# A change to a kernel

A Trainium2 kernel in raw Bass. Each change is traced through the code before it is run; then its result is given, and at the end why.

## The inputs

From the reference program:

~~~python
D_MODEL = 1024
BATCH = 1
SEQ = 128
DEPTH = 2
DEC_BATCH = 1
DEC_SEQ = 128
PAST_LEN = 128
GRID_W = 64
HEAD_DIM = 64
A_HEADS = 6
A_KV_HEADS = 2
A_GROUP = A_HEADS // A_KV_HEADS
WINDOW = 128
B_HEADS = 4
B_DK = 64
B_DV = 64
CHUNK = 64
F_BIAS = 3.0
C_HEADS = 6
C_Q_RANK = 256
C_KV_RANK = 128
C_NOPE = 64
C_ROPE = 32
C_QK = C_NOPE + C_ROPE
C_V = 64
A_Q = A_HEADS * HEAD_DIM
A_KV = A_KV_HEADS * HEAD_DIM
B_QK = B_HEADS * B_DK
B_V = B_HEADS * B_DV
C_OUT = C_HEADS * C_V
D_MIX = A_Q + B_V + C_OUT
IN_SIZES = (A_Q, A_KV, A_KV, B_QK, B_QK, B_V, B_V, 4 * B_HEADS, C_Q_RANK, C_KV_RANK, C_ROPE)
IN_SPLITS = tuple(sum(IN_SIZES[:i + 1]) for i in range(len(IN_SIZES) - 1))
D_IN = sum(IN_SIZES)
D_FF = 2816
N_EXPERTS = 8
TOP_K = 2
D_FF_EXPERT = 3584
N_DENSE = (DEPTH + 1) // 2
N_MOE = DEPTH // 2
Q_BLOCK = 128
ROPE_THETA = 10000.0
EPS = 1e-6
NEG_INF = -1e30
kernel_name = 'hybrid_diffusion_swa_mlstm_mla_step'
~~~

The reference program's inputs, by name, type and shape:

~~~text
x_prompt: float32 [1, 128, 1024]
x_sample: float32 [1, 128, 1024]
c: float32 [1, 1024]
cache_swa_k: float32 [1, 2, 128, 2, 64]
cache_swa_v: float32 [1, 2, 128, 2, 64]
cache_mla_ckv: float32 [1, 2, 128, 128]
cache_mla_krope: float32 [1, 2, 128, 32]
state_mlstm_C: float32 [1, 2, 2, 4, 64, 64]
state_mlstm_n: float32 [1, 2, 2, 4, 64]
state_mlstm_m: float32 [1, 2, 2, 4]
c_ctx: float32 [1024]
ada_w: float32 [2, 1024, 6144]
ada_b: float32 [2, 6144]
norm1_g: float32 [2, 1024]
norm2_g: float32 [2, 1024]
w_in: float32 [2, 1024, 2096]
a_qn_g: float32 [2, 64]
a_kn_g: float32 [2, 64]
a_sink: float32 [2, 6]
b_gate_b: float32 [2, 16]
b_hn_g: float32 [2, 64]
c_qa_g: float32 [2, 256]
c_kva_g: float32 [2, 128]
c_wuq: float32 [2, 256, 576]
c_wukv: float32 [2, 128, 768]
c_qn_g: float32 [2, 96]
c_kn_g: float32 [2, 96]
w_out: float32 [2, 1024, 1024]
ffn_w1: float32 [1, 1024, 2816]
ffn_w3: float32 [1, 1024, 2816]
ffn_w2: float32 [1, 2816, 1024]
moe_router: float32 [1, 1024, 8]
moe_w1: float32 [1, 8, 1024, 3584]
moe_w3: float32 [1, 8, 1024, 3584]
moe_w2: float32 [1, 8, 3584, 1024]
~~~

## The kernel

This version passes the check below. Parts that the changes do not touch are left out, as marked.

~~~python
import concourse.bass as bass
from concourse import mybir
from contextlib import ExitStack
import numpy as np
D = 1024
TOK = 128
DEPTH = 2
KD = D // 128
HD = 64
A_H, A_KV, A_G = 6, 2, 3
B_H = 4
C_H, C_NOPE, C_ROPE, C_V = 6, 64, 32, 64
# ... lines 13 to 16 left out
D_FF, N_EXP, D_FFE = 2816, 8, 3584
# ... lines 18 to 21 left out
N_FF = D_FF // FF
FE = 512
N_FE = D_FFE // FE
SLOT, N_SLOT = 2048, 7
PER_EXPERT = 6 * N_FE
# ... lines 27 to 65 left out
def build_program(nc, I, O):
# ... lines 67 to 69 left out
    with ctx:
# ... lines 71 to 76 left out
        xr = sb("xr", [128, 2, D])
# ... lines 78 to 102 left out
        places = arena[:, N_PARTS:N_PARTS + 6 * TOK].rearrange("p (a s t) -> p a s t", a=3, s=2)
# ... lines 104 to 106 left out
        n_pass = sb("n_pass", [128, 1], i32)
        PS = ctx.enter_context(nc.psum_tensor("PS", [128, 8, 512], f32))
        def K(name, rows=128):
            return cst[0:rows, CONST[name][0]:CONST[name][1]]
# ... lines 111 to 116 left out
        def bank(b, n=512, parts=128, a=0):
            return PS[0:parts, b, a:a + n]
        def banks(b, n, parts=128):
            return PS[0:parts, :, :].rearrange("p b n -> p (b n)")[:, b * 512:b * 512 + n]
        ident = K("ident")
        PICK = K("pick", 8).rearrange("p (c t) -> p c t", c=8)
        SQ, QK, QKT, VC = 0, 1728, 3456, 5760
        V1, KW, KS, NUM, H8 = QKT + 512, QKT + 772, QKT + 1284, QKT + 1540, VC
        SIG, BSQ = QK + 1024, QK + 1280
        ST = 1024
        xn_flat = xnT[:, :, :].rearrange("p k t -> p (k t)")
# ... lines 128 to 133 stand in the diff
        def w_lo(i, n_lo):
            a = SLOT * (N_HI + i % n_lo)
            return parts[:, a:a + SLOT]
        a_hi = parts[:, 5 * SLOT:6 * SLOT].rearrange("p (k t) -> p k t", k=KD)
        a_lo = parts[:, 6 * SLOT:7 * SLOT].rearrange("p (k t) -> p k t", k=KD)
        xe_hi = parts[:, 6 * SLOT:6 * SLOT + 1024].rearrange("p (k t) -> p k t", k=KD)
        xe_lo = parts[:, 6 * SLOT + 1024:7 * SLOT].rearrange("p (k t) -> p k t", k=KD)
        t_hi = parts[:, 7 * SLOT:7 * SLOT + 1024].rearrange("p (b c) -> p b c", b=2)
        t_lo = parts[:, 7 * SLOT + 1024:8 * SLOT].rearrange("p (b c) -> p b c", b=2)
        cols = {}
# ... lines 144 to 151 stand in the diff
        MFB = sb("MFB", [8, 2, 3, 128])
        def c_(s, name, n=None):
            a, w = cols[name]
            return SM(s, a, n or w)
        def slot(n, words=SLOT):
            return ring[:, n % N_SLOT, 0:words]
        loads = []
        def add(words, src, **dims):
            n = len(loads)
            loads.append((slot(n, words).rearrange("p (a c) -> p a c", **dims), src))
# ... lines 162 to 165 left out
        for l in range(DEPTH):
            first["ada", l] = len(loads)
            for n in range(12):
                for k in (0, 4):
                    add(2048, rows(I["ada_w"][l], k, k + 4, 512 * n, 512 * n + 512), a=4)
            first["in", l] = len(loads)
            for n in range(5):
                c0, c1 = IN_CUTS[n:n + 2]
                for k in (0, 4):
                    add(4 * (c1 - c0), rows(I["w_in"][l], k, k + 4, c0, c1), a=4)
            first["uq", l] = add(2 * C_H * C_QK, rows(I["c_wuq"][l], 0, 2, 0, C_H * C_QK), a=2)
# ... lines 177 to 190 left out
        W0 = len(loads)
        S0 = first["w1", 0]
        N_SPLIT = 3 * N_FF
# ... lines 194 to 196 left out
        expert_order = []
        for f in range(N_FE):
            expert_order += [("w1", f, 0), ("w1", f, 1), ("w3", f, 0), ("w3", f, 1)]
            if f:
                expert_order += [("w2", f - 1, 0), ("w2", f - 1, 1)]
        expert_order += [("w2", N_FE - 1, 0), ("w2", N_FE - 1, 1)]
        expert_at = {key: j for j, key in enumerate(expert_order)}
        assert len(expert_order) == PER_EXPERT and PER_EXPERT % N_SLOT == 0
        FULL_PER_EXPERT = 16 * PER_EXPERT // N_SLOT
        slot_full = [sem(f"slot_full{i}") for i in range(N_SLOT)]
        slot_used = sem("slot_used")
        hi_ready = sem("hi_ready")
        split_done = sem("split_done")
# ... lines 210 to 215 left out
        names = ["modrow_ready", "mod_T", "mod_ready", "gate_bc", "gate_copied",
                 "ssq_ready", "xr_ready", "xr_T", "xnT_a", "xnT_d", "x_done",
                 "in_mm", "h_ready",
                 "qkA_ready", "TA", "TA_ready", "SA", "nmA", "PA", "PTA", "PTA_a", "PTA_d", "OA", "oA",
                 "cn_ready", "TC", "TC_ready", "C_mm", "C_heads", "C_headsx", "qkC_ready", "TC1", "TC1_a",
                 "TC1_d", "TC2", "TC2_a", "SC", "nmC", "PC", "PTC", "PTC_a", "PTC_d", "OC", "oC",
                 "absf_ready", "log_ready", "lf_ready", "bc_T", "u_ready", "qkB_T", "uT_S", "run_ready", "M_mm",
                 "Earg_ready", "E_ready", "last_mm", "WT_ready", "ws_arg", "ws_ready", "kw_ready", "num_mm",
                 "state_copied", "oB", "o_T", "oT_a", "oT_d", "out_mm",
# ... lines 225 to 231 stand in the diff
        block = ctx.enter_context(nc.Block())
        @block.sync
        def _(sp):
            for n, (dst, src) in enumerate(loads):
                m = n - N_SLOT
                if is_split(m):
                    sp.wait_ge(split_done, m - S0 + 1)
# ... lines 239 to 249 stand in the diff
                        if kind == "w2":
                            r0 = FE * f + 256 * half
                            src = I["moe_w2"][0][bass.ds(e, 1), r0:r0 + 256, :]
                            src = src.rearrange("e (k p) c -> p (e k) c", p=128)
                            dst = dst.rearrange("p (a c) -> p a c", a=2)
                        else:
                            w = I["moe_" + kind][0]
                            src = w[bass.ds(e, 1), 512 * half:512 * half + 512, FE * f:FE * f + FE]
                            src = src.rearrange("e (k p) c -> p (e k) c", p=128)
                            dst = dst.rearrange("p (a c) -> p a c", a=4)
                        if j < N_SLOT:
# ... lines 261 to 266 stand in the diff
                sp.wait_ge(state_out[l], 16 * 3)
        N_FIRST = 5
        N_SMALL = DEPTH * (len(GAIN) + 4 + 2 * 2 * 2 + 1) + 1
        @block.gpsimd
        def _(pool):
            def load(dst, src, s=small_in, **how):
                pool.dma_start(dst, src, **how).then_inc(s, 16)
            load(R(0, 0, 6144, 2), I["ada_b"][0:1, :].broadcast_to([2, 6144]), adab_in[0])
            for l in range(DEPTH):
                for name in GAIN:
                    if name == "m0":
                        src = I["state_mlstm_m"][0:1, l, :, :].rearrange("a d h -> a (d h)")
                    else:
                        src = I[name][l:l + 1, :]
                    load(G(l, name), src.broadcast_to([128, src.shape[1]]))
                load(ctx_k[:, l, :], I["cache_swa_k"][0, l].rearrange("t g d -> t (g d)"))
                load(ctx_v[:, l, :], I["cache_swa_v"][0, l].rearrange("t g d -> t (g d)"))
                load(ctx_ckv[:, l, :], I["cache_mla_ckv"][0, l])
                load(ctx_kr[:, l, :], I["cache_mla_krope"][0, l])
                for par in range(2):
                    for d in range(2):
                        dst = C0n0[64 * par:64 * par + 64, l, d, :, :]
                        load(dst[:, :, 0:HD], I["state_mlstm_C"][0, l, d, par:B_H:2].rearrange("h k v -> k h v"))
                        load(dst[:, :, HD:HD + 1],
# ... lines 291 to 294 left out
            for l in range(DEPTH):
                u = 2 * l
                def store(dst, src, s=out_sem[l], **how):
                    pool.dma_start(dst, src, **how).then_inc(s, 16)
# ... lines 299 to 318 left out
        def _(pe):
            mm, tr = nc.tensor.matmul, nc.tensor.transpose
            def wait(name, v):
                pe.wait_ge(Q[name], v)
            def weights(n):
                pe.wait_ge(slot_full[n % N_SLOT], 16 * (n // N_SLOT + 1))
                return loads[n][0]
            def split_weights(n, n_lo):
                i = n - S0
                pe.wait_ge(split_done, i + 1)
# ... lines 329 to 334 left out
            def T(out, src):
                k = src.shape[0]
                return tr(out, src, ident[0:k, 0:k])
            pe.wait_ge(first_in, 16 * N_FIRST)
            T(bank(0, 2 * KD), crow[:, :])
            T(bank(1, 4 * KD), ngrow[:, :]).then_inc(setup_T, 1)
            pe.wait_ge(c_ready, 1)
            pe.wait_ge(ng_ready, 1)
            def modulation(l):
                n_gate = [0]
                def rows_of(n):
                    if n >= 2:
                        wait("modrow_ready", 12 * l + n - 1)
                    for k in range(KD):
                        w = weights(first["ada", l] + 2 * n + k // 4)
                        last = mm(bank(n % 2, parts=2), cT[:, k:2 * KD:KD], w[:, k % 4, :], start=(k == 0), stop=(k == KD - 1))
                        if k % 4 == 3 and k < 7:
                            last.then_inc(slot_used, 1)
                    last.then_inc(slot_used, 1)
                def spread(n):
                    wait("modrow_ready", 12 * l + n + 1)
                    j, half = n // 2, n % 2
                    row = modrow[:, n % 2, :]
                    if j in (2, 5):
                        for s in range(2):
# ... lines 360 to 362 left out
                            mm(bank(3 + b % 2), PICK[0:2, s, :], row, start=True, stop=True).then_inc(Q["gate_bc"], 1)
# ... lines 364 to 383 left out
            def in_proj(l):
                for n in range(5):
                    c = IN_CUTS[n + 1] - IN_CUTS[n]
                    for s in range(2):
# ... lines 388 to 390 left out
                        for k in range(KD):
# ... lines 392 to 394 left out
                            if s == 1 and k == 3:
                                last.then_inc(slot_used, 1)
                        last.then_inc(Q["in_mm"] if s == 0 else slot_used, 1)
            def scores_softmax_out(l, s, X, qT, kT, v, n_kt):
# ... lines 399 to 407 left out
                wait("P" + X, u + 1)
# ... lines 409 to 451 left out
            def group_B(l, s):
# ... lines 453 to 485 left out
                if s == 0:
# ... lines 487 to 490 left out
                    mm(out[:, :, 4:8], K("row_first"), m16[:, :, 4:8], start=True, stop=True).then_inc(Q["last_mm"], 1)
# ... lines 492 to 512 left out
            def group_C(l, s):
# ... lines 514 to 536 left out
                if s == 1:
                    last.then_inc(slot_used, 1)
# ... lines 539 to 542 left out
                if s == 1:
# ... lines 544 to 547 left out
                    last.then_inc(slot_used, 1)
# ... lines 549 to 575 left out
            def out_proj(l):
# ... lines 577 to 581 left out
                for n in range(2):
                    for s in range(2):
# ... lines 584 to 587 left out
                        for k in range(KD):
# ... lines 589 to 591 left out
                            if s == 1 and k == 3:
                                last.then_inc(slot_used, 1)
                        last.then_inc(Q["out_mm"] if s == 0 else slot_used, 1)
            def dense_ffn():
                def up(kind, f):
                    hi, lo = split_weights(first[kind, f], 2)
                    for s in range(2):
                        if kind == "w1" and f == 0:
                            wait("xs_ready", s + 1)
                        if kind == "w1" and f >= 2:
                            wait("hT_ready", 2 * (f - 2) + s + 1)
                        for k in range(KD):
                            t = slice(128 * s, 128 * s + 128)
                            last = mm3(bank(2 * (f % 2) + s, FF, a=FF * (kind == "w3")), a_hi[:, k, t], a_lo[:, k, t],
                                       hi[:, k, :], lo[:, k, :], k == 0, k == KD - 1)
                        if s == 0 and kind == "w3":
                            last.then_inc(Q["up_mm"], 1)
                    last.then_inc(slot_used, 1)
                def turn(f):
                    for s in range(2):
                        wait("hid_ready", 2 * f + s + 1)
                        for c in range(2):
                            last = T(bank(2 * (f % 2) + s, 128, a=128 * c), hid[s][:, 128 * c:128 * c + 128])
                        last.then_inc(Q["hid_T"], 1)
                def down(f):
                    hi, lo = split_weights(first["w2", f], 2)
                    for s in range(2):
                        wait("hT_ready", 2 * f + s + 1)
                        for n in range(2):
                            for c in range(2):
                                a = 256 * (f % 2) + 128 * c
                                cols = slice(512 * n, 512 * n + 512)
                                last = mm3(bank(4 + 2 * s + n), t_hi[:, s, a:a + 128], t_lo[:, s, a:a + 128],
                                           hi[:, c, cols], lo[:, c, cols], f == 0 and c == 0, f == N_FF - 1 and c == 1)
                    last.then_inc(slot_used, 1)
                for f in range(N_FF):
                    up("w1", f)
                    if f:
                        turn(f - 1)
                    up("w3", f)
                    if f:
                        down(f - 1)
                turn(N_FF - 1)
                down(N_FF - 1)
            def routing():
                for s in range(2):
                    for k in range(KD):
                        last = T(bank(4 * s + k // 4, 128, a=128 * (k % 4)), xnT[:, k, 128 * s:128 * s + 128])
                    last.then_inc(Q["xn_T"], 1)
                    for k in range(KD):
                        last = mm(bank(4 * s + 2, N_EXP), xnT[:, k, 128 * s:128 * s + 128], router[:, k, :],
# ... lines 643 to 645 left out
                sel = [c_(0, "sel"), c_(1, "sel")]
                mm(bank(3, 8), K("s_lt_t"), sel[0], start=True, stop=True)
                mm(bank(3, 8, a=8), K("s_lt_t"), sel[1], start=True, stop=False)
                mm(bank(3, 8, a=8), K("ones"), sel[0], start=False, stop=True)
                mm(bank(3, 8, a=16), K("ones"), sel[0], start=True, stop=False)
                mm(bank(3, 8, a=16), K("ones"), sel[1], start=False, stop=True).then_inc(Q["pos_mm"], 1)
            def experts():
                wait("pass_ready", 1)
# ... lines 654 to 659 stand in the diff
                        def wait_it(name, per, v):
                            pe.wait_ge(Q[name], it * per + v)
                        def expert_weights(key, a):
# ... lines 663 to 685 stand in the diff
                                hi, lo = expert_weights((kind, f, half), 4)
                                for k in range(4):
                                    last = mm3(bank(b), xe_hi[:, 4 * half + k, :], xe_lo[:, 4 * half + k, :],
                                               hi[:, k, :], lo[:, k, :], half == 0 and k == 0, half == 1 and k == 3)
                                last.then_inc(slot_used, 1)
                        def turn(f):
# ... lines 692 to 697 stand in the diff
                        def down(f):
                            wait_it("e_hT", N_FE, f + 1)
                            for half in range(2):
                                hi, lo = expert_weights(("w2", f, half), 2)
                                for n in range(2):
                                    for c in range(2):
                                        a = 128 * (2 * half + c)
                                        cols = slice(512 * n, 512 * n + 512)
                                        last = mm3(bank(4 + n), t_hi[:, f % 2, a:a + 128], t_lo[:, f % 2, a:a + 128],
# ... lines 707 to 726 stand in the diff
                norm_T(l, 0, 0)
                norm_T(l, 0, 1)
                in_proj(l)
                both(group_A, l)
                both(group_B, l)
                both(group_C, l)
# ... lines 733 to 741 left out
        def _(act):
            A = nc.scalar.activation
            chain = [0]
            def wait(name, v):
                act.wait_ge(Q[name], v)
            def link(ins):
                chain[0] += 1
                ins.then_inc(act_chain, 1)
                act.wait_ge(act_chain, chain[0])
            for dst, src, s in ((crow[0:KD, :], I["c_ctx"].rearrange("(k p) -> k p", p=128), first_in),
# ... lines 752 to 756 left out
                act.dma_start(dst, src).then_inc(s, 16)
            act.wait_ge(setup_T, 1)
            A(cT[:, :], bank(0, 2 * KD), ACT.Silu).then_inc(c_ready, 1)
            def split_hi(n):
                i = n - S0
                act.wait_ge(slot_full[n % N_SLOT], 16 * (n // N_SLOT + 1))
                act.wait_ge(slot_used, n - N_HI + 1)
                A(w_hi(i), slot(n), ACT.Copy).then_inc(hi_ready, 1)
            def norm(l, j, s):
# ... lines 766 to 770 left out
                A(xr[:, s, :], x[:, s, :], ACT.Square, accum_out=c_(s, "ssq")).then_inc(Q["ssq_ready"], 1)
# ... lines 772 to 783 left out
            def in_proj(l):
                for n in range(5):
                    for s in range(2):
# ... lines 787 to 792 left out
                        A(h[:, s, c0:c1], bank(i % 8, c1 - c0), ACT.Copy).then_inc(Q["h_ready"], 1)
            def softmax(l, s, X, scale, n_kt):
# ... lines 795 to 803 left out
                last.then_inc(Q["P" + X], 1)
# ... lines 805 to 807 left out
                A(R(s, QK, n), banks(4 * s, n), ACT.Copy).then_inc(Q["PT" + X + "_a"], 1)
                yield
            def group_A(l, s):
# ... lines 811 to 813 left out
                A(R(s, QKT, n), banks(4 * s, n), ACT.Copy).then_inc(Q["TA_ready"], 1)
                yield
                yield from softmax(l, s, "A", HD ** -0.5, 1 + s)
            def group_B(l, s):
# ... lines 818 to 823 left out
                A(R(s, QKT, 512), bank(4 * s + 1), ACT.Copy).then_inc(Q["qkB_T"], 1)
# ... lines 825 to 832 left out
                if s == 0:
                    wait("ws_arg", l + 1)
                    A(c_(0, "ws"), c_(0, "ws"), ACT.Exp).then_inc(Q["ws_ready"], 1)
# ... lines 836 to 838 left out
                    A(st[:, 260:520], bank(0, 260, 64), ACT.Copy).then_inc(Q["state_copied"], 1)
                yield
            def group_C(l, s):
# ... lines 842 to 844 left out
                A(R(s, QKT, 384 + 128 * s), bank(b0 + 3, 384 + 128 * s), ACT.Copy).then_inc(Q["TC_ready"], 1)
# ... lines 846 to 851 left out
                def kv(set_):
                    src = halves(b0 + 2, 384).rearrange("p a (h d) -> p a h d", h=3)
                    dst = heads[:, 6 + 6 * set_:12 + 6 * set_, 0:C_NOPE].rearrange("p (a h) d -> p a h d", a=2)
                    A(dst, src[:, :, :, 0:C_NOPE], ACT.Copy)
                    dst = R(s, VC + 384 * set_, 384).rearrange("p (a h d) -> p a h d", a=2, h=3)
# ... lines 857 to 867 left out
                A(R(s, QKT, 1024, 96), banks(b0, 1024, 96), ACT.Copy).then_inc(Q["TC1_a"], 1)
                if s == 1:
                    wait("TC2", l + 1)
                    A(R(s, QKT + 2048, 256, 96), bank(b0, 256, 96), ACT.Copy).then_inc(Q["TC2_a"], 1)
# ... lines 872 to 877 left out
            def out_proj(l):
                for s in range(2):
                    wait("o_T", 2 * l + s + 1)
                    A(R(s, QKT, 512), bank(4 * s), ACT.Copy).then_inc(Q["oT_a"], 1)
# ... lines 882 to 885 left out
            def dense_ffn():
                for f in range(N_FF):
                    for s in range(2):
                        if s == 0:
                            wait("up_mm", f + 1)
                        else:
                            summed(act, first["w3", f])
                        A(hid[s][:, 0:FF], bank(2 * (f % 2) + s, FF), ACT.Silu).then_inc(Q["silu_ready"], 1)
                    if f + 1 < N_FF:
                        split_hi(first["w3", f + 1])
                    split_hi(first["w2", f])
                    for s in range(2):
                        wait("hid_T", 2 * f + s + 1)
                        if f >= 2:
                            summed(act, first["w2", f - 2])
                        A(t_hi[:, s, 256 * (f % 2):256 * (f % 2) + 256], bank(2 * (f % 2) + s, 256), ACT.Copy)\
                            .then_inc(Q["hT_hi"], 1)
                    if f + 2 < N_FF:
                        split_hi(first["w1", f + 2])
            def routing():
                for s in range(2):
                    wait("xn_T", s + 1)
                    A(xr[:, s, 0:512], bank(4 * s), ACT.Copy).then_inc(Q["xn_a"], 1)
                    wait("gap_ready", s + 1)
                    A(c_(s, "e2"), c_(s, "e2"), ACT.Exp).then_inc(Q["gap_exp"], 1)
# ... lines 911 to 916 stand in the diff
                        def wait_it(name, per, v):
                            act.wait_ge(Q[name], it * per + v)
                        def hi(kind, f, half):
                            j = expert_at[kind, f, half]
                            n = W0 + j
                            act.wait_ge(slot_full[n % N_SLOT], it * FULL_PER_EXPERT + 16 * (n // N_SLOT + 1))
                            act.wait_ge(slot_used, it * PER_EXPERT + (n - N_HI + 1))
                            A(w_hi(j), slot(n), ACT.Copy).then_inc(hi_ready, 1)
                        def turned(f):
                            wait_it("e_T", N_FE, f + 1)
                            if f >= 2:
                                summed(act, W0 + expert_at["w2", f - 2, 1], it)
# ... lines 929 to 945 stand in the diff
                            A(hid[f % 2], bank(2 * (f % 2)), ACT.Silu).then_inc(Q["e_silu"], 1)
                            if f:
                                hi("w2", f - 1, 0)
                                hi("w2", f - 1, 1)
                            if f + 1 < N_FE:
                                hi("w1", f + 1, 0)
# ... lines 952 to 961 stand in the diff
                norm_out(l, 0, 0)
                norm_out(l, 0, 1)
                in_proj(l)
                if l == 0:
                    act.wait_ge(small_in, 16 * N_SMALL)
# ... lines 967 to 982 left out
        def _(dve):
            v = nc.vector
            TT, TS, STT, RED = v.tensor_tensor, v.tensor_scalar, v.scalar_tensor_tensor, v.tensor_reduce
            chain = [0]
            def wait(name, n):
                dve.wait_ge(Q[name], n)
            def link(ins):
                chain[0] += 1
                ins.then_inc(dve_chain, 1)
                dve.wait_ge(dve_chain, chain[0])
# ... lines 993 to 1006 left out
            def split_lo(n, n_lo=2):
                i = n - S0
                dve.wait_ge(hi_ready, i + 1)
                dve.wait_ge(slot_used, n - n_lo + 1)
                TT(w_lo(i, n_lo), slot(n), w_hi(i).bitcast(f32), ALU.subtract).then_inc(split_done, 1)
            def modulation(l):
                dve.wait_ge(adab_in[l], 16)
                b_ = [0]
                def copies(n):
                    j, half = n // 2, n % 2
# ... lines 1017 to 1045 left out
            def norm(l, j, s):
# ... lines 1047 to 1050 left out
                TS(xr[:, s, :], x[:, s, :], r, None, ALU.mult).then_inc(Q["xr_ready"], 1)
            def norm_out(l, j, s):
# ... lines 1053 to 1058 left out
                if nu in (2, 3):
# ... lines 1060 to 1063 left out
                    TT(a_lo[:, :, t], xnT[:, :, t], a_hi[:, :, t].bitcast(f32), ALU.subtract).then_inc(Q["xs_ready"], 1)
# ... lines 1065 to 1074 left out
            def softmax(l, s, X, scale, n_kt):
# ... lines 1076 to 1081 left out
                if X == "A":
# ... lines 1083 to 1085 left out
                    TS(c_(s, "nm"), c_(s, "mx"), -1.0, None, ALU.mult).then_inc(Q["nm" + X], 1)
                else:
                    TS(c_(s, "nm"), c_(s, "mx"), -scale, None, ALU.mult).then_inc(Q["nm" + X], 1)
                yield
                wait("P" + X, u + 1)
# ... lines 1091 to 1095 left out
                v.tensor_copy(R(s, QK + n, all_ - n), banks(4 * s, all_)[:, n:all_]).then_inc(Q["PT" + X + "_d"], 1)
# ... lines 1097 to 1099 left out
                TT(o[:, s, a:a + 384].rearrange("p (h d) -> p h d", d=HD), bank(4 * s + 3, 384).rearrange("p (h d) -> p h d", d=HD),
                   c_(s, "rinv").unsqueeze(2).broadcast_to([128, 6, HD]), ALU.mult).then_inc(Q["o" + X], 1)
# ... lines 1102 to 1130 left out
            def group_B(l, s):
# ... lines 1132 to 1140 left out
                STT(two("absf"), fg, -1.0, fg, ALU.mult, ALU.max).then_inc(Q["absf_ready"], 1)
# ... lines 1142 to 1146 left out
                STT(two("lf"), fg, 0.0, two("expl"), ALU.min, ALU.subtract).then_inc(Q["lf_ready"], 1)
# ... lines 1148 to 1151 left out
                TT(two("u"), li, bank(4 * s, 8).rearrange("p (d h) -> p d h", d=2), ALU.subtract).then_inc(Q["u_ready"], 1)
# ... lines 1153 to 1171 left out
                if s == 0:
                    wait("last_mm", l + 1)
                    TT(c_(0, "ws"), c_(0, "u"), bank(0, 8, a=288), ALU.subtract).then_inc(Q["ws_arg"], 1)
# ... lines 1175 to 1230 left out
            def group_C(l, s):
# ... lines 1232 to 1271 left out
                v.tensor_copy(R(s, QKT + 1024, n - 1024, 96), banks(4 * s, n, 96)[:, 1024:n]).then_inc(Q["TC1_d"], 1)
# ... lines 1273 to 1298 left out
            def dense_ffn():
                split_lo(first["w3", 0])
                for f in range(N_FF):
# ... lines 1302 to 1309 left out
                    for s in range(2):
                        wait("hT_hi", 2 * f + s + 1)
                        a = slice(256 * (f % 2), 256 * (f % 2) + 256)
                        TT(t_lo[:, s, a], bank(2 * (f % 2) + s, 256), t_hi[:, s, a].bitcast(f32), ALU.subtract)\
                            .then_inc(Q["hT_ready"], 1)
                    split_lo(first["w2", f])
                summed(dve, first["w2", N_FF - 1])
# ... lines 1317 to 1319 left out
            def routing():
                for s in range(2):
                    wait("xn_T", s + 1)
                    v.tensor_copy(xr[:, s, 512:1024], bank(4 * s + 1)).then_inc(Q["xn_d"], 1)
                    wait("logits_mm", s + 1)
                    lg, v8, i8, idx = c_(s, "lg"), c_(s, "v8"), c_(s, "i8").bitcast(u32), c_(s, "if")
                    link(v.tensor_copy(lg, bank(4 * s + 2, 8)))
                    link(v.max(v8, lg))
                    link(v.max_index(i8, v8, lg))
                    v.tensor_copy(idx, i8[:, 0:2])
                    TT(c_(s, "e2"), v8[:, 1:2], v8[:, 0:1], ALU.subtract).then_inc(Q["gap_ready"], 1)
                    wait("gap_exp", s + 1)
                    link(TS(c_(s, "w1"), c_(s, "e2"), 1.0, None, ALU.add))
                    link(v.reciprocal(c_(s, "w1"), c_(s, "w1")))
# ... lines 1334 to 1365 stand in the diff
                            dve.wait_ge(slot_used, it * PER_EXPERT + (W0 + j - 3 + 1))
                            TT(w_lo(j, 3), slot(W0 + j), w_hi(j).bitcast(f32), ALU.subtract).then_inc(split_done, 1)
                        def turned(f):
                            wait_it("e_hT_hi", N_FE, f + 1)
                            TT(t_lo[:, f % 2, :], bank(6 + f % 2), t_hi[:, f % 2, :].bitcast(f32), ALU.subtract)\
# ... lines 1371 to 1382 stand in the diff
                            if f:
# ... lines 1384 to 1407 stand in the diff
            for l in range(DEPTH):
                norm(l, 0, 0)
                norm(l, 0, 1)
                modulation(l)
                norm_out(l, 0, 0)
# ... lines 1413 to 1421 left out
                if l == 0:
                    split_lo(first["w1", 0])
# ... lines 1424 to 1451 left out
~~~

## The check

Each version is built for the chip and then run in the instruction-level simulator with its race detector on. The run must end, and the outputs must be finite and agree with the reference within bounds. A version can fail by a data race, a semaphore race, a deadlock, NaN or inf, wrong values, a read of memory that it has not written, or a refusal by the build. The simulator fills memory that was never written with NaN and refuses most reads of bytes that still belong to an earlier tile.

## Change 1, to the kernel above

~~~diff
--- before.py
+++ after.py
@@ -128,6 +128,7 @@
         hid = [xn_flat[:, 0:512], xn_flat[:, 512:1024]]
         y_e = xn_flat[:, 1024:2048]
         acc = o[:, :, :].rearrange("p s (n c) -> p (s n) c", c=512)
+        SCAT_BANKS = (2, 3, 6, 7)
         P, PG, PGT = places[:, 0], places[:, 1], places[:, 2]
         def w_hi(i):
             return parts[:, SLOT * (i % N_HI):SLOT * (i % N_HI) + SLOT]
@@ -144,8 +145,8 @@
         at = 0
         for name, w in (("var", 18), ("rs", 18), ("tmp", 18), ("bits", 18), ("mx", 6), ("nm", 6), ("ls", 6), ("es", 6),
                         ("g16", 16), ("absf", 8), ("expl", 8), ("lf", 8), ("m16", 16), ("u", 8), ("em", 8), ("a", 8),
-                        ("mo", 8), ("ws", 8), ("lg", 8), ("v8", 8), ("i8", 8), ("if", 2), ("sel", 8), ("gt", 8),
-                        ("eq", 8), ("posm", 8), ("ssq", 1), ("e2", 1), ("w1", 1), ("w2", 1), ("cnt", 1), ("rinv", 6)):
+                        ("mo", 8), ("ws", 8), ("lg", 8), ("v8", 8), ("i8", 8), ("if", 2), ("sel", 8),
+                        ("gt", 2 * N_EXP + 1), ("eq", 8), ("posm", 2 * N_EXP + 1), ("ssq", 1), ("e2", 1), ("w1", 1), ("w2", 1), ("cnt", 1), ("rinv", 6)):
             cols[name] = (at, w)
             at += w
         assert at <= 320
@@ -225,7 +226,7 @@
                  "up_mm", "silu_ready", "hid_ready", "hid_T", "hT_hi", "hT_ready", "xs_hi", "xs_ready",
                  "xn_T", "xn_a", "xn_d", "logits_mm", "gap_ready", "gap_exp", "sel_ready", "pos_mm", "pass_ready",
                  "P_ready", "gather_mm", "Pg_T", "xe_hi", "xe_ready", "Pg_a", "e_silu", "e_hid", "e_T", "e_hT_hi", "e_hT",
-                 "y_a", "y_d", "scat_mm", "acc_done", "places_moved"]
+                 "y_a", "y_d", "scat_mm", "zeroed", "acc_done"]
         Q = {n: sem(n) for n in names}
         def summed(eng, n, it=None):
             eng.wait_ge(slot_used, n + 1 if it is None else it * PER_EXPERT + (n + 1))
@@ -239,11 +240,8 @@
                 elif m >= 0:
                     sp.wait_ge(slot_used, m + 1)
                 sp.dma_start(dst, src).then_inc(slot_full[n % N_SLOT], 16)
-            sp.wait_ge(Q["pass_ready"], 1)
-            passes = sp.value_load(n_pass[0:1, 0:1], min_val=1, max_val=2)
-            with sp.Fori(0, passes) as p:
-                with sp.Fori(0, N_EXP) as e:
-                    it = p * N_EXP + e
+            def expert_loads(e, it):
+                if True:
                     for j, (kind, f, half) in enumerate(expert_order):
                         n = W0 + j
                         dst = slot(n)
@@ -261,6 +259,13 @@
                             sp.wait_ge(slot_used, n - N_SLOT + 1)
                         sp.wait_ge(split_done, it * PER_EXPERT + (N_SPLIT + j - N_SLOT + 1))
                         sp.dma_start(dst, src).then_inc(slot_full[n % N_SLOT], 16)
+            with sp.Fori(0, N_EXP) as e:
+                expert_loads(e, e)
+            sp.wait_ge(Q["pass_ready"], 1)
+            passes = sp.value_load(n_pass[0:1, 0:1], min_val=1, max_val=2)
+            with sp.Fori(1, passes) as p:
+                with sp.Fori(0, N_EXP) as e:
+                    expert_loads(e, p * N_EXP + e)
             sp.wait_ge(y_out, 32)
             for l in range(DEPTH):
                 sp.wait_ge(out_sem[l], 16 * 4)
@@ -654,6 +659,21 @@
                 wait("xn_a", 2)
                 wait("xn_d", 2)
                 passes = pe.value_load(n_pass[0:1, 0:1], min_val=1, max_val=2)
+                def gather():
+                    for half in range(2):
+                        for k in range(4):
+                            for s in range(2):
+                                a = 512 * half + 128 * k
+                                last = mm(bank(2 + half, 128, a=128 * k), xr[:, s, a:a + 128], P[:, s, :],
+                                          start=(s == 0), stop=(s == 1))
+                        last.then_inc(Q["gather_mm"], 1)
+                def scatter():
+                    for s in range(2):
+                        for n in range(2):
+                            mm(bank(SCAT_BANKS[2 * s + n]), PGT[:, s, :], y_e[:, 512 * n:512 * n + 512], start=True, stop=True)\
+                                .then_inc(Q["scat_mm"], 1)
+                wait("P_ready", 1)
+                gather()
                 with pe.Fori(0, passes) as p:
                     with pe.Fori(0, N_EXP) as e:
                         it = p * N_EXP + e
@@ -663,23 +683,12 @@
                             j = expert_at[key]
                             pe.wait_ge(split_done, it * PER_EXPERT + (N_SPLIT + j + 1))
                             return [w.rearrange("p (a c) -> p a c", a=a) for w in (w_hi(j), w_lo(j, 3))]
-                        wait_it("P_ready", 1, 1)
-                        for half in range(2):
-                            for k in range(4):
-                                for s in range(2):
-                                    last = mm(bank(6 + half, 128, a=128 * k), xr[:, s, 512 * half + 128 * k:512 * half + 128 * k + 128],
-                                              P[:, s, :], start=(s == 0), stop=(s == 1))
-                            last.then_inc(Q["gather_mm"], 1)
-                        wait_it("acc_done", 4, 1)
-                        for s in range(2):
-                            last = T(bank(1, 128, a=128 * s), PG[:, s, :])
-                        last.then_inc(Q["Pg_T"], 1)
                         def up(kind, f):
                             b = 2 * (f % 2) + (kind == "w3")
                             if f >= 2:
                                 wait_it("e_hid", N_FE, f - 1)
-                            elif kind == "w3" and f == 0:
-                                wait_it("Pg_a", 1, 1)
+                            elif f == 1:
+                                wait_it("acc_done", 4, 1 + (kind == "w3"))
                             for half in range(2):
                                 if f == 0 and kind == "w1":
                                     wait_it("xe_ready", 2, half + 1)
@@ -692,6 +701,10 @@
                             wait_it("e_hid", N_FE, f + 1)
                             if f >= 2:
                                 wait_it("e_hT", N_FE, f - 1)
+                            if f == 0:
+                                wait_it("acc_done", 4, 3)
+                            if f == 1:
+                                wait_it("Pg_a", 1, 1)
                             for c in range(4):
                                 last = T(bank(6 + f % 2, 128, a=128 * c), hid[f % 2][:, 128 * c:128 * c + 128])
                             last.then_inc(Q["e_T"], 1)
@@ -707,20 +720,29 @@
                                                    hi[:, c, cols], lo[:, c, cols], f == 0 and half == 0 and c == 0,
                                                    f == N_FE - 1 and half == 1 and c == 1)
                                 last.then_inc(slot_used, 1)
-                        for f in range(N_FE):
-                            up("w1", f)
-                            if f:
-                                turn(f - 1)
-                            up("w3", f)
-                            if f:
-                                down(f - 1)
-                        turn(N_FE - 1)
-                        down(N_FE - 1)
+                        up("w1", 0)
                         wait_it("y_a", 1, 1)
                         wait_it("y_d", 1, 1)
-                        for s in range(2):
-                            for n in range(2):
-                                mm(bank(2 * s + n), PGT[:, s, :], y_e[:, 512 * n:512 * n + 512], start=True, stop=True).then_inc(Q["scat_mm"], 1)
+                        scatter()
+                        up("w3", 0)
+                        for f in range(1, N_FE):
+                            up("w1", f)
+                            turn(f - 1)
+                            if f == 1:
+                                wait_it("acc_done", 4, 4)
+                                for s in range(2):
+                                    last = T(bank(7, 128, a=128 * s), PG[:, s, :])
+                                last.then_inc(Q["Pg_T"], 1)
+                            up("w3", f)
+                            if f == N_FE - 1:
+                                wait_it("P_ready", 1, 2)
+                                gather()
+                                turn(f)
+                            down(f - 1)
+                        down(N_FE - 1)
+                pe.wait_ge(Q["y_a"], passes * N_EXP + 1)
+                pe.wait_ge(Q["y_d"], passes * N_EXP + 1)
+                scatter()
             for l in range(DEPTH):
                 modulation(l)
                 wait("mod_ready", l + 1)
@@ -911,6 +933,13 @@
             def experts():
                 act.wait_ge(Q["pass_ready"], 1)
                 passes = act.value_load(n_pass[0:1, 0:1], min_val=1, max_val=2)
+                def xe_high(it, ahead):
+                    for half in range(2):
+                        act.wait_ge(Q["gather_mm"], it * 2 + (2 * ahead + half + 1))
+                        A(xe_hi[:, 4 * half:4 * half + 4, :].rearrange("p k t -> p (k t)"), bank(2 + half), ACT.Copy)\
+                            .then_inc(Q["xe_hi"], 1)
+                xe_high(0, 0)
+                act.wait_ge(Q["zeroed"], 1)
                 with act.Fori(0, passes) as p:
                     with act.Fori(0, N_EXP) as e:
                         it = p * N_EXP + e
@@ -929,17 +958,16 @@
                             A(t_hi[:, f % 2, :], bank(6 + f % 2), ACT.Copy).then_inc(Q["e_hT_hi"], 1)
                         hi("w1", 0, 0)
                         hi("w1", 0, 1)
-                        for half in range(2):
-                            wait_it("gather_mm", 2, half + 1)
-                            A(xe_hi[:, 4 * half:4 * half + 4, :].rearrange("p k t -> p (k t)"), bank(6 + half), ACT.Copy)\
-                                .then_inc(Q["xe_hi"], 1)
-                        wait_it("Pg_T", 1, 1)
-                        A(PGT.rearrange("p s t -> p (s t)"), bank(1, 256), ACT.Copy).then_inc(Q["Pg_a"], 1)
+                        act.wait_ge(slot_used, it * PER_EXPERT + W0)
+                        A(y_e[:, 0:512], bank(4), ACT.Copy).then_inc(Q["y_a"], 1)
                         hi("w3", 0, 0)
                         for f in range(N_FE):
                             hi("w3", f, 1)
                             if f:
                                 turned(f - 1)
+                            if f == 1:
+                                wait_it("Pg_T", 1, 1)
+                                A(PGT.rearrange("p s t -> p (s t)"), bank(7, 256), ACT.Copy).then_inc(Q["Pg_a"], 1)
                             summed(act, W0 + expert_at["w1", f, 1], it)
                             if f >= 2:
                                 wait_it("e_T", N_FE, f - 1)
@@ -952,10 +980,11 @@
                                 hi("w1", f + 1, 1)
                                 hi("w3", f + 1, 0)
                         hi("w2", N_FE - 1, 0)
+                        xe_high(it, 1)
+                        turned(N_FE - 1)
                         hi("w2", N_FE - 1, 1)
-                        turned(N_FE - 1)
-                        summed(act, W0 + PER_EXPERT - 1, it)
-                        A(y_e[:, 0:512], bank(4), ACT.Copy).then_inc(Q["y_a"], 1)
+                act.wait_ge(slot_used, passes * (N_EXP * PER_EXPERT) + W0)
+                A(y_e[:, 0:512], bank(4), ACT.Copy).then_inc(Q["y_a"], 1)
             for l in range(DEPTH):
                 norm(l, 0, 0)
                 norm(l, 0, 1)
@@ -1334,32 +1363,54 @@
                     link(TT(c_(s, "w2"), c_(s, "w1"), c_(s, "e2"), ALU.mult))
                     i1, i2 = idx[:, 0:1], idx[:, 1:2]
                     TS(c_(s, "eq"), K("iota8"), i2, None, ALU.is_equal)
-                    TS(c_(s, "gt"), K("iota8"), i1, c_(s, "w1"), ALU.is_equal, ALU.mult)
+                    TS(c_(s, "gt", 8), K("iota8"), i1, c_(s, "w1"), ALU.is_equal, ALU.mult)
                     link(TS(c_(s, "sel"), K("iota8"), i1, None, ALU.is_equal))
-                    STT(c_(s, "gt"), c_(s, "eq"), c_(s, "w2"), c_(s, "gt"), ALU.mult, ALU.add)
+                    STT(c_(s, "gt", 8), c_(s, "eq"), c_(s, "w2"), c_(s, "gt", 8), ALU.mult, ALU.add)
                     TT(c_(s, "sel"), c_(s, "sel"), c_(s, "eq"), ALU.add).then_inc(Q["sel_ready"], 1)
                 wait("sel_ready", 2)
                 wait("pos_mm", 1)
                 for s in range(2):
-                    link(STT(c_(s, "posm"), bank(3, 8, a=8 * s), 1.0, c_(s, "sel"), ALU.add, ALU.mult))
-                    link(TS(c_(s, "posm"), c_(s, "posm"), -1.0, None, ALU.add))
+                    link(STT(c_(s, "posm", 8), bank(3, 8, a=8 * s), 1.0, c_(s, "sel"), ALU.add, ALU.mult))
+                    link(TS(c_(s, "posm", 8), c_(s, "posm", 8), -1.0, None, ALU.add))
+                    TS(c_(s, "posm")[:, 8:16], c_(s, "posm", 8), -float(TOK), None, ALU.add)
+                    v.tensor_copy(c_(s, "gt")[:, 8:16], c_(s, "gt", 8))
+                    v.memset(c_(s, "posm")[:, 16:17], -1.0)
+                    link(v.memset(c_(s, "gt")[:, 16:17], 0.0))
                 link(RED(c_(0, "cnt"), bank(3, 8, a=16), AX.X, ALU.max))
                 link(TS(c_(0, "cnt"), c_(0, "cnt"), float(TOK), 1.0, ALU.is_gt, ALU.add))
                 v.tensor_copy(n_pass[:, :], c_(0, "cnt")).then_inc(Q["pass_ready"], 1)
             def experts():
-                v.memset(acc, 0.0).then_inc(Q["acc_done"], 1)
+                v.memset(acc, 0.0)
+                v.memset(PGT, 0.0)
+                wait("xn_a", 2)
+                v.memset(banks(4, 1024), 0.0).then_inc(Q["zeroed"], 1)
+                wait("zeroed", 1)
                 wait("pass_ready", 1)
                 passes = dve.value_load(n_pass[0:1, 0:1], min_val=1, max_val=2)
+                def make_places(i):
+                    for s in range(2):
+                        pos = c_(s, "posm")[:, bass.ds(i, 1)]
+                        TS(P[:, s, :], K("iota"), pos, None, ALU.is_equal)
+                        last = TS(PG[:, s, :], K("iota"), pos, c_(s, "gt")[:, bass.ds(i, 1)], ALU.is_equal, ALU.mult)
+                    last.then_inc(Q["P_ready"], 1)
+                def xe_low(it, ahead):
+                    for half in range(2):
+                        dve.wait_ge(Q["xe_hi"], it * 2 + (2 * ahead + half + 1))
+                        k = slice(4 * half, 4 * half + 4)
+                        TT(xe_lo[:, k, :].rearrange("p k t -> p (k t)"), bank(2 + half),
+                           xe_hi[:, k, :].rearrange("p k t -> p (k t)").bitcast(f32), ALU.subtract)\
+                            .then_inc(Q["xe_ready"], 1)
+                def add_scattered(it):
+                    for i in range(4):
+                        dve.wait_ge(Q["scat_mm"], it * 4 + (i + 1))
+                        TT(acc[:, i, :], acc[:, i, :], bank(SCAT_BANKS[i]), ALU.add).then_inc(Q["acc_done"], 1)
+                make_places(0)
+                xe_low(0, 0)
                 with dve.Fori(0, passes) as p:
                     with dve.Fori(0, N_EXP) as e:
                         it = p * N_EXP + e
                         def wait_it(name, per, n):
                             dve.wait_ge(Q[name], it * per + n)
-                        for s in range(2):
-                            pos = c_(s, "posm")[:, bass.ds(e, 1)]
-                            TS(P[:, s, :], K("iota"), pos, None, ALU.is_equal)
-                            last = TS(PG[:, s, :], K("iota"), pos, c_(s, "gt")[:, bass.ds(e, 1)], ALU.is_equal, ALU.mult)
-                        last.then_inc(Q["P_ready"], 1)
                         def lo(kind, f, half):
                             j = expert_at[kind, f, half]
                             dve.wait_ge(hi_ready, it * PER_EXPERT + (N_SPLIT + j + 1))
@@ -1371,12 +1422,8 @@
                                 .then_inc(Q["e_hT"], 1)
                         lo("w1", 0, 0)
                         lo("w1", 0, 1)
-                        for half in range(2):
-                            wait_it("xe_hi", 2, half + 1)
-                            k = slice(4 * half, 4 * half + 4)
-                            TT(xe_lo[:, k, :].rearrange("p k t -> p (k t)"), bank(6 + half),
-                               xe_hi[:, k, :].rearrange("p k t -> p (k t)").bitcast(f32), ALU.subtract)\
-                                .then_inc(Q["xe_ready"], 1)
+                        dve.wait_ge(slot_used, it * PER_EXPERT + W0)
+                        v.tensor_copy(y_e[:, 512:1024], bank(5)).then_inc(Q["y_d"], 1)
                         lo("w3", 0, 0)
                         for f in range(N_FE):
                             lo("w3", f, 1)
@@ -1384,24 +1431,29 @@
                                 turned(f - 1)
                                 lo("w2", f - 1, 0)
                                 lo("w2", f - 1, 1)
+                            else:
+                                add_scattered(it)
+                                lo("w1", 1, 0)
+                                lo("w1", 1, 1)
                             wait_it("e_silu", N_FE, f + 1)
                             summed(dve, W0 + expert_at["w3", f, 1], it)
                             TT(hid[f % 2], hid[f % 2], bank(2 * (f % 2) + 1), ALU.mult).then_inc(Q["e_hid"], 1)
-                            if f + 1 < N_FE:
+                            if 1 <= f and f + 1 < N_FE:
                                 lo("w1", f + 1, 0)
                                 lo("w1", f + 1, 1)
+                            if f + 1 < N_FE:
                                 lo("w3", f + 1, 0)
+                            if f == 2:
+                                wait_it("Pg_T", 1, 1)
+                                make_places(it + 1)
                         lo("w2", N_FE - 1, 0)
+                        xe_low(it, 1)
+                        turned(N_FE - 1)
                         lo("w2", N_FE - 1, 1)
-                        turned(N_FE - 1)
-                        summed(dve, W0 + PER_EXPERT - 1, it)
-                        v.tensor_copy(y_e[:, 512:1024], bank(5)).then_inc(Q["y_d"], 1)
-                        wait_it("acc_done", 4, 1)
-                        for i in range(4):
-                            wait_it("scat_mm", 4, i + 1)
-                            TT(acc[:, i, :], acc[:, i, :], bank(i), ALU.add).then_inc(Q["acc_done"], 1)
-                    v.tensor_scalar(K("iota"), K("iota"), float(TOK), None, ALU.add).then_inc(Q["places_moved"], 1)
-                    dve.wait_ge(Q["places_moved"], p + 1)
+                dve.wait_ge(slot_used, passes * (N_EXP * PER_EXPERT) + W0)
+                v.tensor_copy(y_e[:, 512:1024], bank(5)).then_inc(Q["y_d"], 1)
+                add_scattered(passes * N_EXP)
+                dve.wait_ge(Q["acc_done"], passes * (4 * N_EXP) + 4)
                 for s in range(2):
                     for n in range(2):
                         residual(1, 1, s, n, acc[:, 2 * s + n, :], hid[0])
~~~

### Trace

1. Hunks in order.
   - `SCAT_BANKS = (2, 3, 6, 7)` is new.
   - `gt` and `posm` grow from 8 to 17 columns.
   - Semaphore `places_moved` goes and `zeroed` comes.
   - SP: the first pass of expert loads runs before `pass_ready`, then `Fori(1, passes)`.
   - PE: gather moves to banks 2 and 3, one expert ahead. Scatter moves into the next iteration, on SCAT_BANKS. The `PG` transpose goes to bank 7 at f=1. A final scatter follows the loop.
   - ACT: `xe_high` is hoisted, `y_a` comes early, `Pg_a` comes at f=1, and there is a tail copy.
   - DVE: positions are widened, memsets zero acc, PGT and banks 4–5, and `make_places`, `xe_low` and `add_scattered` are restructured.

2. Space. The named widths up to `ls`, `es` sum 18·4+6·4=96. `g16` 16 gives 112, `absf expl lf` 136, `m16` 152, `u em a mo ws lg v8 i8` 216, `if` 218, `sel` 226, `gt` 243, `eq` 251, `posm` 268, five singles 273, `rinv` 279. `assert at <= 320` holds.

3. `c_(s, "posm", 8)` uses `n or w`, so it gives 8 columns. `c_(s,"posm")` gives 17. Index `it+1` reaches 16 at most (passes=2, it=15), and column 16 is the -1.0/0.0 sentinel. With passes=1 the last lookahead is index 8, the second-pass column, whose gather is scattered by nobody. Column 8+e is posm−128: unselected tokens hold -1, so -129, matching no iota value. Selected tokens below 128 go negative. Same values as shifting iota by 128.

4. Routing chain on DVE. `TS(...[:, 8:16], c_(s,"posm",8))` follows a linked write. The copy of `gt` reads the STT's result, which was followed by `sel_ready` and `wait("sel_ready", 2)`; engine-attached completion of the last sel TT stands later on the same FIFO queue. The `link` on the last memset, then `pass_ready`, cover columns 8–16 before `make_places(0)` waits on `pass_ready`.

5. SP first pass. Can w1..w2 loads of expert 0 start before `pass_ready`? Waits: j<7 `slot_used` n−6, then `split_done` it·42+(N_SPLIT+j−6). These protect slots, and `W0` loads precede. SP then runs it=0..7 with `bass.ds(e,1)`. Second loop `Fori(1, passes)`: with passes=1 it is empty; with 2, it=8+e. The counts are unchanged. A zero-trip loop with a register bound rests on the builder's loop form; `Fori(0, passes)` was already dynamic.

6. Do early loads collide with `parts` or arena users? The ring is separate from `parts`; the split is what writes `parts`, and ACT and DVE do that inside `experts()`.

7. Gather before the loop. `wait("P_ready",1)` needs DVE `make_places(0)`, which needs `zeroed`, `xn_a` 2 and `pass_ready`; none needs PE's loop. Banks 2, 3 hold logits of s=0 (bank 2) and positions (bank 3). DVE's reads of both precede `pass_ready`, which PE awaits. Bank 3's `cnt` read is linked before it.

8. `v.memset(banks(4,1024))` covers banks 4, 5. Bank 4's reader is ACT `xn_a` 2, awaited; bank 5's reader is DVE's own `xn_d`. Is PE writing 4/5 then? Routing's transposes for s=1 end with `xn_T`, which DVE awaited. Bank 6 holds s=1 logits, untouched by the memset. PE's next bank 4/5 write is `down(0)`, far later.

9. PGT memset: `places` is in arena after N_PARTS; its earlier users are done if the phase is ordered. Later readers: `scatter()` after `y_a`/`y_d`, DVE `y_d` following in FIFO. ACT waits `zeroed`, which sits on the last memset; VectorE is strict FIFO with completion in order for such ops, and `wait("zeroed",1)` follows. `acc` memset likewise completes first. acc lives on `o`, used before by out_proj, finished.

10. `y_e = xn_flat[:,1024:2048]`: readers of xnT are routing matmuls on PE, complete by `logits_mm`, hence `pass_ready`. ACT copies after `pass_ready`. Fine. `hid` too.

11. First trip, it=0. ACT: `xe_high(0,0)` waits `gather_mm` 1, 2. DVE `xe_low(0,0)` waits `xe_hi` 1, 2. Both read bank 2+half; DVE waits on ACT's read. PE has nothing in 2, 3 until `scatter`, after `up("w1",0)` which waits `xe_ready` 1 and 2. So banks 2, 3 are free.
   `slot_used ≥ W0`: all earlier weights used; true. ACT copies bank 4 into y_e, DVE bank 5. These are zeros at it=0.

12. PE: `up("w1",0)` on bank 0, then y waits, then scatter to 2, 3, 6, 7. DVE: `lo w1 0`, `y_d`, `lo w3 0 0`, `lo w3 0 1`, then `add_scattered(it)`. Does `lo w3 0 1` block scatter? `w_lo` uses three slots: it waits `slot_used ≥ W0+j−3+1`. For j=2 (w3,0,0), W0+0; j=3 (w3,0,1) waits W0+1, the first half of `up w1`. PE reaches this as w1 halves need only splits 0, 1 and `xe_ready`. No cycle. Next `lo("w1",1,0)`, j=4: W0+2, both w1 halves. j=5: W0+3, needs `up("w3",0)` half 0: splits done. Good.

13. The order of lo calls must match expert_order, since `split_done` counts. Order: w1 0, w3 0, w1 1 (j4,5), w3 1 (6,7), w2 0 (8,9), w1 2, w3 2, w2 1. DVE f=0: w3 0 1 (3), w1 1 (4,5), then `lo w3 1 0` (6); f=1: w3 1 1 (7), turned(0), w2 0 (8,9), w1 2 (10,11), w3 2 0 (12). Monotone.
   ACT f=0: hi w3 0 1 (3), summed, silu, w1 1 (4,5), w3 1 0 (6); f=1: (7), turned(0), Pg_a, summed w1 1, silu, w2 0 (8,9). Agrees. hi j=4 comes after silu(0), which needs only w1 0 sums.

14. DVE deadlock question at f=0: it now does `lo w1 1 0/1` before `e_silu` 1. Needs `hi_ready` j4, j5, after ACT's silu(0). ACT hi j=5 waits `slot_used ≥ W0+5−N_HI+1`. N_HI appears as 5 parts (`w_lo` at SLOT·(N_HI+…), a_hi at 5·SLOT is dense phase with n_lo 2; expert xe at 6·SLOT with 3 lo slots), so N_HI=3: W0+3, `up w3 0` half 0, no DVE need beyond split j=2. ACT j=6 needs W0+4: `up w3 0` half 1, split j=3 done. Closes.

15. PE at f=1: `up("w1",1)` on bank 2 waits `acc_done` 1: DVE's add of bank 2. Order in DVE: `add_scattered` precedes. `turn(0)`: `e_hid` 1, `acc_done` 3 (bank 6); T into bank 6. Then `acc_done` 4, PG transposed into bank 7. `up("w3",1)` on bank 3 waits `acc_done` 2. The per-it value is it·4+v, four increments each trip. Good.
   Are `e_hid`'s DVE needs met before `turn(0)`? `summed` w3 0 1 counts j=3: PE did it before. Yes.

16. PG source: `make_places(it)` wrote PG; T reads at f=1; `Pg_T`. DVE's next write at f=2 waits `Pg_T` it+1. P: previous gather at f=6 of the prior trip, reading P for `it`; for the next `make_places` at f=2, gather finished long before, as DVE's `xe_low` waited `xe_hi`, after `gather_mm`. PGT: ACT writes at f=1 after `Pg_T`; PE's scatter reading old PGT preceded those transposes in PE order and completion. Next scatter after `y_a` it+2, ACT FIFO after `Pg_a`. PE waits `Pg_a` in `turn(1)` before overwriting bank 7.

17. Does ACT's `Pg_T` wait cycle? ACT f=1: hi j=7 waits W0+5, `up w1 1` half 0, needing split 4, `acc_done` 1: fine. `turned(0)` waits `e_T` 1. `Pg_T` needs `acc_done` 4. Fine. DVE f=1: lo j=7 waits W0+5; `turned(0)` waits `e_hT_hi`. `lo w2 0` j=8 waits `hi_ready` j8, after silu(1): w1 1 sums, fine; `slot_used` W0+6 is `up w1 1` half 1. j=9: W0+7, `up w3 1` half 0. Fine.

18. Bank 7 at `turn(1)` (f=2): waits `Pg_a`, `e_hid` 2.

19. Last turn, f=6. PE: up w1 6 (bank 0), turn(5) (bank 7), up w3 6 (bank 1), `P_ready` it+2, gather into banks 2, 3, turn(6) (bank 6), down(5), down(6). Bank 2/3 last used by f=5: silu(5) and e_hid 6 read them; `turn(5)` waits `e_hid` 6. Good. `turn(6)` waits `e_hid` 7 and `e_hT` 5.
   `make_places(it+1)` at f=2 gives `P_ready` it+2: initial 1 plus it+1. Matches.

20. Tail of ACT at f=6: hi w3 6 1, turned(5), silu(6), hi w2 5 0, 5 1, then `hi w2 6 0`, `xe_high(it,1)`, `turned(6)`, `hi w2 6 1`. j: w2 5 =38, 39; w2 6 = 40, 41. hi 40 waits W0+38: 38 uses, i.e. through j=37 (`up w3 6`). hi 39 waits W0+37. Hi 41 waits W0+39: j=38, `down(5)` half 0, after `turn(6)` on PE: needs split 38. DVE: lo 38, 39 come at f=6 before `e_hid` 7; lo 39 waits W0+37, half 0 of `up w3 6`. Then e_hid 7; lo 40 waits W0+38; `xe_low`; turned(6); lo 41 waits W0+39. `turned(6)` also waits `summed` w2 4, done. No cycle: gather needs only `P_ready`.

21. Is xe overwritten while read? `xe_high(it,1)` waits `gather_mm` after `up w3 6` on PE, in order. MATMULs complete in order. t_hi/t_lo lie at 7·SLOT, separate. `gather_mm` count: first 2, wait it·2+2+half+1: correct. `xe_ready` it·2+half+1: correct.

22. Next trip: ACT hi w1 0 0 then `slot_used ≥ (it)·42+W0` means down(6) complete; y copies from banks 4, 5. DVE lo w1 0 0 waits count fine. Does y_e overwrite race with the scatter reading y_e? Prior scatter finished before `slot_used` rose so far. PE's next bank 4/5 writes, `down(0)`, follow `y_a`/`y_d`. Scatter to 6, 7: turn(5) in bank 7 was read by turned(5), turn(6) in bank 6 by ACT and DVE `turned(6)`; `down(6)` waits `e_hT` 7. Banks 2, 3 read by xe_low: `up w1` waits `xe_ready`. Closed.

23. ACT copies bank 4 while DVE reads bank 5: different banks. `acc_done` adds for bank 2 while PE writes bank 3: different banks.

24. After the loop: waits `passes·8·42+W0` and `y_a ≥ passes·8+1` use register expressions, as `it·…` did. Scatter overwrites banks 2, 3 (gather unused but `xe_low` reads them). Is that ordered? `y_d` final is DVE after `xe_low`. ACT reads likewise precede `y_a`. `add_scattered(passes·8)`, then `acc_done` passes·32+4: total 4·(passes·8+1). Correct; residual writes `hid[0]` after. y for the last expert uses PGT of that expert from its f=1. Correct pairing throughout.

25. Semaphore maxima shrink or stay. SP no longer waits on pass before loading; the `slot_used` and `split_done` waits carry it. SP's `value_load` follows the `pass_ready` wait. iota is no longer modified, harmless.

26. Weighing: the riskiest access is gather into banks 2, 3 at f=6, closed by `wait_it("e_hid", N_FE, f + 1)` in `turn(5)`; next, `make_places` overwriting PG, closed by `wait_it("Pg_T", 1, 1)`. Residual doubt lies in the zero-trip `Fori(1, passes)` and in same-engine DVE ordering of `make_places`. No fault was found; the forecast is that it passes.

Verdict before the run: it passes the check (chance of passing: 77 in 100).

### Result

The version deadlocked.

~~~text
DeadlockException: Deadlock detected!
simulate(): machine quiescent with 5 timeline(s) still parked — deadlock:
  The program has branches, so an instruction said to be still to come may never run.
  Core 0: SP is stuck at I-638 (DMACopy, kernel.py:261): split_done (Sem109) is 369 and must be >= 370. Everything found on this core that adds to it has run; DVE I-7894 (TensorTensor, kernel.py:1418) is the last in program order.
  Core 0: PL is stuck at I-7960 (EventSemaphore, just after kernel.py:322): barrier_Pool_Activation_PE_DVE_SP_gather (Sem96) is 3 and must be >= 4. SP I-7957 (Drain) would add 1, but comes 98 instructions after I-638, where SP is stuck.
  Core 0: ACT is stuck at I-7952 (EventSemaphore, just after kernel.py:987): barrier_Pool_Activation_PE_DVE_SP_release (Sem97) is 0 and must be >= 1. PL I-7961 (EventSemaphore) would add 4, but comes 1 instruction after I-7960, where PL is stuck.
  Core 0: DVE is stuck at I-7956 (EventSemaphore, just after kernel.py:1311): barrier_Pool_Activation_PE_DVE_SP_release (Sem97) is 0 and must be >= 1. PL I-7961 (EventSemaphore) would add 4, but comes 1 instruction after I-7960, where PL is stuck.
  Core 0: PE is stuck at I-7954 (EventSemaphore, just after kernel.py:673): barrier_Pool_Activation_PE_DVE_SP_release (Sem97) is 0 and must be >= 1. PL I-7961 (EventSemaphore) would add 4, but comes 1 instruction after I-7960, where PL is stuck.
~~~

## Trying a fix

SP, `kernel.py:261`, waits for `split_done` 370. The wait asks for `it * PER_EXPERT + (N_SPLIT + j - N_SLOT + 1)`. Eight experts of 42 splits end at the reported 369, so `N_SPLIT` is 33; 370 = 8·42 + 33 + 7 - 7 + 1 means `it` 8, `j` 7. DVE has made every split and left its loop, so `passes` is 1, yet SP is in pass 1: `Fori(1, passes)` ran its body once on an empty range, against step 5. That line set it off; the barrier waits follow. The repair here is a runtime loop with at least one trip. Only seven loads fit before expert 0's splits, which follow `pass_ready`, so peeling those seven keeps the early start. The other runtime loops start at 0 and are sound.

~~~diff
--- before.py
+++ after.py
@@ -241,7 +241,8 @@
                     sp.wait_ge(slot_used, m + 1)
                 sp.dma_start(dst, src).then_inc(slot_full[n % N_SLOT], 16)
-            def expert_loads(e, it):
+            def expert_loads(e, it, start, stop):
                 if True:
-                    for j, (kind, f, half) in enumerate(expert_order):
+                    for j in range(start, stop):
+                        kind, f, half = expert_order[j]
                         n = W0 + j
                         dst = slot(n)
@@ -260,11 +261,16 @@
                         sp.wait_ge(split_done, it * PER_EXPERT + (N_SPLIT + j - N_SLOT + 1))
                         sp.dma_start(dst, src).then_inc(slot_full[n % N_SLOT], 16)
-            with sp.Fori(0, N_EXP) as e:
-                expert_loads(e, e)
+            expert_loads(0, 0, 0, N_SLOT)
             sp.wait_ge(Q["pass_ready"], 1)
             passes = sp.value_load(n_pass[0:1, 0:1], min_val=1, max_val=2)
-            with sp.Fori(1, passes) as p:
-                with sp.Fori(0, N_EXP) as e:
-                    expert_loads(e, p * N_EXP + e)
+            with sp.Fori(0, passes) as p:
+                with sp.Fori(0, N_EXP - 1) as e:
+                    expert_loads(e, p * N_EXP + e, N_SLOT, PER_EXPERT)
+                    expert_loads(e + 1, p * N_EXP + e + 1, 0, N_SLOT)
+                expert_loads(N_EXP - 1, p * N_EXP + (N_EXP - 1), N_SLOT, PER_EXPERT)
+                expert_loads(0, p * N_EXP + N_EXP, 0, N_SLOT)
+            for j in range(N_SLOT):
+                n = W0 + j
+                sp.wait_ge(slot_full[n % N_SLOT], passes * (N_EXP * FULL_PER_EXPERT) + 16 * (n // N_SLOT + 1))
             sp.wait_ge(y_out, 32)
             for l in range(DEPTH):
~~~

Both loops now run at least once, and the load order is unchanged. After the last expert, seven unused loads refill the ring; their highest `split_done` wait is 336 + 33 + 6 - 6 = 369, which is reached. The closing waits count exactly those completions, one more per slot. The new risks are the `e + 1` index into the weights, register expressions and a fault hidden behind the deadlock. PE, ACT and DVE had already reached the final barrier, so passing is likely. Chance of passing: 86 in 100.

The patched version passed the check.

The run confirms that SP finishes once no runtime range can be empty. The patch cures the fault; it keeps the early loads that can go out before `pass_ready`. It gives up a tidy end: seven refills that no engine reads, and waits on `slot_full` for them. The deadlock showed `passes` at 1, so the two-pass path is not proven; the patched version was not run on a chip.

## Why change 1 failed

The deciding rule, that a `Fori` with a runtime bound runs its body once even on an empty range, comes from the message's arithmetic. Before the change `Fori(0, passes)` with `min_val=1` could never be empty, which protected SP. A chip executing the same program would hang on that wait; the Trainium skill, in "Debugging Trainium Hangs", names unsatisfiable semaphore waits as a cause.

The trace in hindsight. Step 5 went wrong: "`Fori(0, passes)` was already dynamic" does not carry over. `value_load(n_pass[0:1, 0:1], min_val=1, max_val=2)` makes the old range one or two trips. The new lower bound 1 meets `min_val=1` and makes emptiness an ordinary case: `n_pass` is 1 unless some expert gets more than `TOK` tokens, as the `cnt` lines show. Step 5's "The counts are unchanged" is false for the same reason: with `passes` at 1, SP issued seven loads of a ninth expert and stuck at the eighth. Step 26 kept the doubt about the zero-trip loop but forecast a pass without working out what one stray body would wait for. The `split_done` order in step 13 holds, and the patched version keeps it.

Step 25 is false where it says that semaphore maxima "shrink or stay": `scat_mm` now ends at 4·(8·`passes`+1) instead of 4·8·`passes`, and `acc_done`, `y_a`, `y_d`, `P_ready`, `gather_mm`, `xe_hi` and `xe_ready` end higher too, because of the extra scatter at the end and the gather that runs one expert ahead. Nothing in these results turned on that step.

To carry over. Where the runtime bound of a `Fori` can make its range empty, as when a peeled first pass turns `Fori(0, n)` into `Fori(1, n)` with `n` at least 1, check the trip count at the minimum, and work out which semaphore value a body run once too often would wait for. Peel so that the remaining range is never empty, or branch around the loop when it is.
